# A change to a kernel

A Trainium2 kernel in raw Bass. Each change is traced through the code before it is run; then its result is given, and at the end why.

## The inputs

From the reference program:

~~~python
D_MODEL = 1024
BATCH = 1
SEQ = 512
DEPTH = 2
HEAD_DIM = 64
A_HEADS = 8
A_KV_HEADS = 2
B_GROUPS = ((128, 1), (512, 4), (2048, 16))
B_HEADS_PER_GROUP = 4
B_HEADS = len(B_GROUPS) * B_HEADS_PER_GROUP
GRID_W = 64
ROPE_THETA = 10000.0
Q_BLOCK = 128
N_EXPERTS = 16
N_GROUPS = 4
EXPERTS_PER_GROUP = N_EXPERTS // N_GROUPS
TOP_K = 2
D_EXPERT = 256
LN_EPS = 1e-5
RMS_EPS = 1e-6
DN_ALPHA = (2.0 * DEPTH) ** 0.25
DN_BETA = (8.0 * DEPTH) ** -0.25
A_Q = A_HEADS * HEAD_DIM
A_KV = A_KV_HEADS * HEAD_DIM
B_W = B_HEADS * HEAD_DIM
B_OUT = B_HEADS_PER_GROUP * HEAD_DIM
N_IN = A_Q + 2 * A_KV + 3 * B_W + 2 * D_MODEL
IN_SPLITS = (A_Q, A_Q + A_KV, A_Q + 2 * A_KV, A_Q + 2 * A_KV + B_W,
             A_Q + 2 * A_KV + 2 * B_W, A_Q + 2 * A_KV + 3 * B_W)
EPS = 1e-6
D_FF = 4 * D_MODEL
N_EVEN = (DEPTH + 1) // 2
N_ODD = DEPTH // 2
CHUNK = 128
BLOCK_Q = 128
REL_BUCKETS = 32
REL_MAX_DIST = 128
N_BIAS_HEADS = 8
SSD_D_INNER = D_MODEL
SSD_HEAD_DIM = 64
SSD_GROUPS = 4
def setup_inputs(seed=0):
    out = dict(first_inputs(seed))
    for name, value in second_inputs(seed + 1).items():
        if name != "x":
            out[name + "_2"] = value
    return out
def setup_inputs(seed=0):
    import zlib
    import numpy as np
    out = dict(_drawn_inputs(seed))
    spreads = {}
    factors = {'b_ada': 3.191,
     'q_norm_g': 8.0,
     'k_norm_g': 21.918,
     'router_bias': 2.669,
     'e_conv_b_2': 5.899,
     'e_D_2': 16.072,
     'o_sinks_2': 8.0}
    for name, (base, spread) in spreads.items():
        noise = np.random.default_rng([zlib.crc32(name.encode()), seed]).standard_normal(out[name].shape)
        drawn = base * np.exp(spread * noise) if base else spread * noise
        out[name] = jnp.asarray(drawn.astype(out[name].dtype))
    for name, factor in factors.items():
        out[name] = (out[name] * factor).astype(out[name].dtype)
    return out
~~~

## The kernel

This version passes the check below. Parts that the changes do not touch are left out, as marked.

~~~python
import itertools
import math
from contextlib import ExitStack, contextmanager
import numpy as np
import concourse.bass as bass
from concourse import mybir
F32 = mybir.dt.float32
F32R = mybir.dt.float32r
ALU = mybir.AluOpType
ACT = mybir.ActivationFunctionType
AX = mybir.AxisListType.X
P = 128
S = 512
NT = S // P
D = 1024
KD = D // P
# ... lines 17 to 23 left out
N_EXP, EPG, D_EXP = 16, 4, 256
SIDE = 128
BLOCKS = (2 * S + N_EXP * (P - 1)) // P
# ... lines 27 to 30 left out
HALF = 2048
# ... lines 32 to 34 left out
BIAS_W = 640
# ... lines 36 to 47 left out
def stage(nc, names):
    nc.reset_free_semaphores(sorted(nc.free_semaphores))
    with ExitStack() as c:
        sems = [c.enter_context(nc.semaphore(fresh(n))) for n in names.split()]
# ... lines 52 to 55 left out
        nc.multi_engine_barrier(nc.engines, sems_to_clear=range(nums[0], nums[-1] + 1))
def bcast(ap, axis, n):
    u = ap.unsqueeze(axis)
    return u.to_broadcast([n if i == axis else d for i, d in enumerate(u.shape)])
def chain(pe, out, lhs, rhs, ks, first=True, last=True):
    for i, k in enumerate(ks):
        mm = pe.matmul(out, lhs(k), rhs(k), start=first and i == 0, stop=last and i == len(ks) - 1)
# ... lines 63 to 73 left out
class Weights:
# ... lines 75 to 77 left out
        self.landed, (self.high, self.low, self.read) = sems[0:2], sems[2:5]
# ... lines 79 to 86 left out
    def split_high(self, act, u, i, dmas, words=HALF):
        act.wait_ge(self.landed[i], dmas)
        act.wait_ge(self.read, 2 * u + i + 1)
        self.k.nc.scalar.copy(self.k.parts[0][:, i, 0:words], self.k.ring[:, i, 0:words]).then_inc(self.high, 1)
    def start_low(self, pool):
        pool.nop().then_inc(self.low, 2)
    def split_low(self, pool, u, i, words=HALF):
        pool.wait_ge(self.high, 2 * u + i + 1)
        self.k.nc.gpsimd.tensor_tensor(self.k.parts[1][:, i, 0:words], self.k.ring[:, i, 0:words],
                                       self.k.parts[0][:, i, 0:words].bitcast(F32), ALU.subtract).then_inc(self.low, 1)
# ... lines 97 to 105 left out
    def low_ready(self, pe, u, i):
        pe.wait_ge(self.low, 2 * u + i + 3)
# ... lines 108 to 111 left out
    def part(self, a, i, kt, n):
        return self.k.parts[a][:, i, 0:kt * n].rearrange("p (k n) -> p k n", k=kt)
def pair_of(nc, c, name, shape, side=None):
    return tuple(c.enter_context(nc.sbuf_tensor(fresh(name + e), shape, F32R, side=side)) for e in ("_hi", "_lo"))
def constants():
# ... lines 117 to 151 left out
    hot = np.zeros((33, BIAS_W), f)
# ... lines 153 to 170 left out
class Core:
    def __init__(self, nc, c, A, K):
        self.nc, self.A, self.K = nc, A, K
        sb = lambda n, s: c.enter_context(nc.sbuf_tensor(fresh(n), s, F32))
        self.x = sb("x_res", [P, NT, D])
        self.ring = sb("ring", [P, 2, HALF])
        self.parts = tuple(c.enter_context(nc.sbuf_tensor(n, [P, 2, HALF], F32R)) for n in ("w_hi", "w_lo"))
        self.ident = sb("ident_sb", [P, P])
        self.mod = sb("mod", [P, 48])
        self.cond = sb("cond", [P, 2, KD])
        self.ps = c.enter_context(nc.psum_tensor("ps", [P, 8, 512], F32))
# ... lines 182 to 191 left out
        self.scratch = nc.dram_tensor("scratch", [4 * S * D], F32, kind="Internal").ap()
# ... lines 193 to 204 left out
    for part, others in ((0, (0, 1)), (1, (0,))):
# ... lines 206 to 213 left out
def feature_unit(k, pe, W, hT, u, b, before=None):
# ... lines 215 to 228 left out
def start_up(k, x_source, w, b):
    nc, A = k.nc, k.A
    with ExitStack() as c:
        craw = c.enter_context(nc.sbuf_tensor(fresh("craw"), [P, 2, KD], F32))
        slots = c.enter_context(nc.sbuf_tensor(fresh("first_slots"), [P, 4, KD, 512], F32))
        acc = c.enter_context(nc.sbuf_tensor(fresh("first_acc"), [P, 4, 512], F32))
        H = 8
        hot, rel = c.enter_context(nc.sbuf_tensor(fresh("hot"), [33, BIAS_W], F32)), c.enter_context(nc.sbuf_tensor(fresh("rel"), [33, H], F32))
# ... lines 237 to 298 left out
class SideColumns:
    NAMES = "cols0_landed cols1_landed cols_sum cols_step"
    COUNT = 12
    def __init__(self, k, c, sems, which, width):
        self.k, self.which, self.width = k, which, width
        self.landed, (self.sum, self.step) = sems[0:2], sems[2:4]
        self.slots = c.enter_context(k.nc.sbuf_tensor(fresh("cols_slots"), [P, 2, KD, width], F32))
        self.acc = c.enter_context(k.nc.sbuf_tensor(fresh("cols_acc"), [P, self.COUNT * width], F32))
# ... lines 307 to 311 left out
    def work(self, dve, s, i, round_, at):
        V, slot, acc, cond = self.k.nc.vector, self.slots[:, i], self.acc[:, bass.ds(at, self.width)], self.k.cond[:, self.which, :]
# ... lines 314 to 319 left out
class Handover:
    NAMES = ("row_landed rows_made row_out tile_done y_out half_sq y_sum y_root x_added x_sq x_root in_made turned high_out low_out "
             "gate_out hand_step")
    def __init__(self, k, c, sems, y, out, xn, junk, sums=None, gains=None, rows=None, whole=False, late_rows=None):
        sb = lambda name, s: c.enter_context(k.nc.sbuf_tensor(fresh(name), s, F32))
        self.k, self.y, self.out, self.xn, self.junk, self.sums, self.gains, self.whole = k, y, out, xn, junk, sums, gains, whole
# ... lines 326 to 335 left out
        ps = self.k.ps
# ... lines 337 to 406 left out
    def high(self, act, t):
# ... lines 408 to 419 left out
        V, y, x = self.k.nc.vector, self.y[:, t, :], self.k.x[:, t, :]
# ... lines 421 to 424 left out
    def modulate(self, dve, t, link):
        V, xn = self.k.nc.vector, self.xn[:, t % 2, :]
# ... lines 427 to 447 left out
def by_tile(k, pe, W, u, hand, src, kt):
    half = kt // 2
    wv = [[W.part(a, i, half, 512) for a in range(2)] for i in range(2)]
    def part(t, i):
        for a, others in ((0, (0, 1)), (1, (0,))):
            (W.low_ready if a else W.high_ready)(pe, u, i)
            for q in range(half):
                for o in others:
                    mm = pe.matmul(k.ps[:, 4 + t, :], src[o][:, half * i + q, t * P:(t + 1) * P], wv[i][a][:, q, :],
                                   start=i == 0 and a == 0 and q == 0 and o == 0, stop=i == 1 and a == 1 and q == half - 1)
        return mm
# ... lines 459 to 556 left out
class Heads:
    NAMES = "start_done gated sq_made ms_made rooted y_made turned high_out low_out head_step"
    def __init__(self, k, c, sems, src, out, nh, before=None, after=None, column=None, row=None, squares=None):
        sb = lambda name, s: c.enter_context(k.nc.sbuf_tensor(fresh(name), s, F32))
        self.k, self.src, self.out, self.nh, self.before, self.after, self.column, self.row = k, src, out, nh, before, after, column, row
# ... lines 562 to 593 left out
        V, y, m = self.k.nc.vector, self.src[:, t, :], self.ms[:, t, :]
# ... lines 595 to 599 left out
        ins = V.tensor_tensor(self.per_head(y), self.per_head(y), bcast(m, 2, D // self.nh), ALU.mult)
# ... lines 601 to 613 left out
    def high(self, act, t):
# ... lines 615 to 621 left out
    def low(self, dve, t):
        dve.wait_ge(self.high_out, t + 1)
        V, cols = self.k.nc.vector, slice(t * P, (t + 1) * P)
        lo, hi = self.out[1][:, :, cols], self.out[0][:, :, cols].bitcast(F32)
# ... lines 626 to 629 left out
def norm_projection(k, w, y, first, heads, ahead, next_ahead, hand_of=None):
    nc = k.nc
    half = KD // 2
    with ExitStack() as c:
# ... lines 634 to 638 left out
        y_done, row_in = sems[15:17]
        hand, mod = hand_of(c, sems[17:]) if hand_of is not None else (None, None)
        row = None
        if hand is not None:
            y_done = hand.y_out
# ... lines 644 to 678 left out
        def _(pe):
            pe.nop().then_inc(W.read, 2)
            wv = [[W.part(a, i, half, 512) for a in range(2)] for i in range(2)]
            def part(t, i):
                pe.wait_ge(H.high_out, t + 1)
                W.high_ready(pe, 0, i)
                for a, o in ((0, 0), (0, 1), (1, 0)):
                    if o:
                        pe.wait_ge(H.low_out, t + 1)
                    if a:
                        W.low_ready(pe, 0, i)
                    for q in range(half):
                        mm = pe.matmul(k.ps[:, t, :], out[o][:, half * i + q, t * P:(t + 1) * P], wv[i][a][:, q, :],
                                       start=i == 0 and a == 0 and o == 0 and q == 0, stop=i == 1 and a == 1 and q == half - 1)
                return mm
# ... lines 694 to 805 left out
class SidePieces:
# ... lines 807 to 809 left out
    def __init__(self, k, c, sems, which, src, dst, slots=4):
        self.n = slots
        self.k, self.which, self.src, self.dst = k, which, src, dst
        self.landed, self.stored, (self.used, self.step) = sems[0:4], sems[4:6], sems[6:8]
        self.slots = c.enter_context(k.nc.sbuf_tensor(fresh("pieces"), [P, self.n, self.ROWS, self.WIDTH], F32))
        self.acc = c.enter_context(k.nc.sbuf_tensor(fresh("piece_sums"), [P, 2, self.WIDTH], F32))
# ... lines 816 to 824 left out
    def work(self, dve, j):
        V, (s, r) = self.k.nc.vector, divmod(j, self.EACH)
        slot, acc, cond = self.slots[:, j % self.n], self.acc[:, s % 2, :], self.k.cond[:, self.which(s), :]
# ... lines 828 to 849 left out
        sb = lambda n_, s: c.enter_context(k.nc.sbuf_tensor(fresh(n_), s, F32))
# ... lines 851 to 879 left out
        V, k, n, nr, bcol, out = self.k.nc.vector, self.k, self.n, self.nr, self.bcol, self.out
# ... lines 881 to 892 left out
        sb = lambda n, s, t=F32: c.enter_context(k.nc.sbuf_tensor(fresh(n), s, t))
        self.k = k
        self.wr, self.wp = sb("wr", [P, KD, N_EXP]), pair_of(k.nc, c, "wr", [P, KD, N_EXP])
        self.rb, self.before = sb("rb", [P, N_EXP]), sb("before_sb", [P, 4, 4])
# ... lines 897 to 908 left out
        V = self.k.nc.vector
# ... lines 910 to 917 left out
def norm_to_hT(k, out, rms, eps, scale, shift, affine=None, store=None, src=None, mod=None, router=None, ahead=None, reload=None):
# ... lines 919 to 922 left out
    with ExitStack() as c:
        sb = lambda n, s: c.enter_context(nc.sbuf_tensor(fresh(n), s, F32))
        xn = k.ring[:].rearrange("p b n -> p (b n)").rearrange("p (t d) -> p t d", t=NT)
# ... lines 926 to 959 left out
        def _(dve):
# ... lines 961 to 1014 left out
            for q in range(KD):
                dve.wait_ge(high_out, q + 1)
                hi, lo = out[0][:, q, :].bitcast(F32), out[1][:, q, :]
# ... lines 1018 to 1105 left out
    U = len(plan)
# ... lines 1107 to 1109 left out
        sb = lambda n, s: c.enter_context(nc.sbuf_tensor(fresh(n), s, F32))
# ... lines 1111 to 1271 left out
def order_v0(k, v0c, v0):
    n = BG * (HD + 1)
    back = k.scratch[0:S * n]
# ... lines 1275 to 1291 left out
def attention(k, groups, loads=(), space=None, late=(), ahead=None, warm=12, round_at=None):
    nc = k.nc
    with ExitStack() as c:
        sb = lambda n, s: c.enter_context(nc.sbuf_tensor(fresh(n), s, F32))
# ... lines 1296 to 1366 left out
        def _(act):
# ... lines 1368 to 1391 left out
            for i in range(N + 1):
# ... lines 1393 to 1398 left out
                if v >= 0 and by_act[v]:
# ... lines 1400 to 1402 left out
                    nc.scalar.copy(pT[v % 2], k.ps[:, 2 + v % 2, :]).then_inc(t_act, 1)
# ... lines 1404 to 1462 left out
def branches(k, w_in, wa, wb, wo, hT, T, tail_of, sums, b, g1, g2, ahead, w_side):
# ... lines 1464 to 1468 left out
    with ExitStack() as c:
        sb = lambda n, s: c.enter_context(nc.sbuf_tensor(fresh(n), s, F32))
# ... lines 1471 to 1476 left out
        (block, *sems, gate_out, moved, rows_landed, rows_done, rows_out, f_in, f_done, ob_done, t_done, o_high, o_low,
# ... lines 1478 to 1484 left out
        U = [T["U0"][:], T["U12"][:, :, 0], T["U12"][:, :, 1]]
# ... lines 1486 to 1525 left out
        def _(act):
            def split(u, i):
                W.split_high(act, u, i, 16 * (u + 1) if u < 4 else 64 + 32 * (u - 3), 1536 if u >= 4 else HALF)
            def transposed_high(q):
                act.wait_ge(t_done, q + 1)
                nc.scalar.copy(oT[0][:, q, :], k.ps[:, q % 4, :]).then_inc(o_high, 1)
            act.nop().then_inc(W.high, 1)
# ... lines 1533 to 1548 left out
            for h in range(4):
                for m in (2 * h, 2 * h + 1):
                    act.wait_ge(pair_sum, m + 1)
                    nc.scalar.copy(mT[0][:, m, :], tmp[:, 0, m % 2, :]).then_inc(m_high, 1)
# ... lines 1553 to 1558 left out
        def _(pe):
# ... lines 1560 to 1569 left out
            def heads_a(i):
# ... lines 1571 to 1573 left out
                for q in range(4):
                    for t in range(NT):
                        mm = pe.transpose(k.ps[:, q, t * P:(t + 1) * P], T["oa"][:, t, q * P:(q + 1) * P], k.ident[:])
                    mm.then_inc(t_done, 1)
# ... lines 1578 to 1586 left out
            for q in range(2):
# ... lines 1588 to 1590 left out
                mm.then_inc(t_done, 1)
# ... lines 1592 to 1608 left out
        def _(dve):
# ... lines 1610 to 1651 left out
            def low_of(q):
                dve.wait_ge(o_high, q + 1)
                V.tensor_tensor(oT[1][:, q, :], k.ps[:, q % 4, :], oT[0][:, q, :].bitcast(F32), ALU.subtract).then_inc(o_low, 1)
# ... lines 1655 to 1661 left out
            def merge_low(m):
                dve.wait_ge(m_high, m + 1)
                V.tensor_tensor(mT[1][:, m, :], tmp[:, 0, m % 2, :], mT[0][:, m, :].bitcast(F32), ALU.subtract).then_inc(merged, 1)
# ... lines 1665 to 1680 left out
def out_projection(k, hT, wo, g1, affine, scale, shift, router, early, ahead):
    nc = k.nc
    with ExitStack() as c:
        sb = lambda n, s: c.enter_context(nc.sbuf_tensor(fresh(n), s, F32))
        more = pair_of(nc, c, "w_out_more", [P, 2, HALF])
        gb, xn, exact, tmp = sb("gb", [P, 2, D]), sb("x_normed", [P, 2, D]), sb("modulated", [P, 2, D]), sb("tmp_o", [P, 2, 512])
# ... lines 1687 to 1695 left out
        part = lambda n, a, i: (k.parts, more)[n][a][:, i, :]
# ... lines 1697 to 1714 left out
        def _(pe):
            def product_of(t, n):
                o = k.ps[:, 2 * t + n, :]
                w = [[part(n, a, i).rearrange("p (k n) -> p k n", k=4) for i in range(2)] for a in range(2)]
                for i in range(2):
                    pe.wait_ge(high, 2 * n + i + 1)
# ... lines 1721 to 1754 left out
        def _(act):
            def split_high(n, i):
                if n:
                    act.wait_ge(landed[i], 16)
                else:
                    act.wait_ge(k.ahead[i], ahead)
                nc.scalar.copy(part(n, 0, i), raw(n, i)).then_inc(high, 1)
# ... lines 1762 to 1770 left out
            def modulate(t):
# ... lines 1772 to 1780 left out
                nc.scalar.copy(hT[0][:, :, tile(t)], u).then_inc(high_out, 1)
            act.nop().then_inc(high, 1)
# ... lines 1783 to 1796 left out
        def _(dve):
            link = Link(dve, step)
            V = nc.vector
            def split_low(n, i):
                dve.wait_ge(high, 2 * n + i + 1)
                V.tensor_tensor(part(n, 1, i), raw(n, i), part(n, 0, i).bitcast(F32), ALU.subtract).then_inc(low, 1)
# ... lines 1803 to 1830 left out
            def low_part(t):
                if t in by_scalar:
                    dve.wait_ge(high_out, by_scalar.index(t) + 1)
                V.tensor_tensor(hT[1][:, :, tile(t)], in_blocks(t), hT[0][:, :, tile(t)].bitcast(F32), ALU.subtract).then_inc(low_out, 1)
# ... lines 1835 to 1873 left out
class BlockUnits:
# ... lines 1875 to 1880 left out
        self.place = {u: s for s, u in enumerate(self.order)}
    def read(self, kind, b):
        return self.place[kind, b] + 1
    def slot(self, s):
        return s % RAW
    def turn(self, s):
        return (s - RAW) // RAW + 1
    def previous(self, s):
# ... lines 1889 to 1895 stand in the diff
        self.k, self.wg, self.wu = k, wg, wu
        self.raw_sep, self.yb, self.xb = sb("raw_sep", [P, 2, HALF]), sb("y_block", [P, 2, D]), sb("x_block", [P, 2, D])
        self.units = BlockUnits()
    def first(self, s):
        return self.raw_sep[:, s, :] if s < 2 else (self.xb, self.yb)[s - 2][:].rearrange("p b n -> p (b n)")
# ... lines 1901 to 1905 left out
def moe(k, l, hT, wg, wu, wd, grow, router, early):
    nc = k.nc
    G = N_EXP // EPG
    U = BlockUnits()
    with ExitStack() as c:
# ... lines 1911 to 1917 stand in the diff
        sel = sb("sel_r", [P, NT * G, EPG])
        gt, eq = sb("gt_r", [P, NT * G, EPG, EPG]), sb("eq_r", [P, NT * G, EPG, EPG])
        top = sb("top_r", [P, NT * G, EPG])
        grp, gm, den = sb("grp_r", [P, NT, G]), sb("gm_r", [P, NT, G]), sb("den_r", [P, NT])
        nb, start, shift = sb("nb_r", [P, N_EXP]), sb("start_r", [P, N_EXP]), sb("shift_r", [P, N_EXP])
        slot = sb("slot_r", [P, NT, N_EXP])
        pick, total = sb("pick_r", [P, 2, NT]), sb("total_r", [P, NT])
        rows = sb("rows_r", [P, 2, NT], mybir.dt.int32)
        of_f, of = sb("of_f", [P, BLOCKS - N_EXP]), sb("of_r", [P, BLOCKS - N_EXP], mybir.dt.int32)
# ... lines 1927 to 1933 stand in the diff
        raw = lambda s: early.first(s) if s < RAW else raw_sep[:, U.slot(s), :] if U.slot(s) < 2 else k.ring[:, U.slot(s) - 2, :]
        def part(a, s):
            q = s % PARTS
            if q < 2:
# ... lines 1938 to 1951 stand in the diff
        NB = BLOCKS
        def low_ready(eng, s):
            eng.wait_ge(low_dve, s + 1)
        @block.sync
        def _(sp):
            expert = {b: b for b in range(N_EXP)}
            def x_rows(b):
                if b >= DIRECT + 2:
                    sp.wait_ge(t_done, b - 1)
                sp.dma_start(xb[:, b % 2, :], k.slots_x[b * P:(b + 1) * P, :]).then_inc(x_landed[b % 2], 16)
            for s, (kind, b) in enumerate(U.order):
                if s < RAW:
                    continue
# ... lines 1965 to 1970 stand in the diff
                if U.previous(s) is not None:
                    low_ready(sp, U.previous(s))
                if kind == "A" and N_EXP <= b + 1 < NB:
                    n = b + 1 - N_EXP
                    expert[b + 1] = bass.ds(sp.value_load(of[0:1, n:n + 1], min_val=0, max_val=N_EXP - 1), 1)
                e, dst, done = expert[b] if b >= N_EXP else slice(b, b + 1), raw(s), raw_landed[U.slot(s)]
                if kind == "C":
# ... lines 1978 to 1985 left out
        def _(pool):
            pool.wait_ge(rows_done, 1)
            for t in range(NT):
                pool.wait_ge(x_rows_out, t + 1)
                for i in range(2):
                    nc.gpsimd.indirect_dma_start(k.slots_x, bass.IndirectOffsetOnAxis(rows[:, i, t:t + 1], 0), xn[:, t, :], None).then_inc(scattered, 16)
            low_ready(pool, len(U.order) - 1)
            for i in range(2):
                pool.wait_ge(y_stored[i], 16 * ((NB + 1 - i) // 2))
# ... lines 1995 to 1999 left out
        def _(pe):
# ... lines 2001 to 2008 left out
            def rows_back(t):
                if t >= 2:
                    pe.wait_ge(x_rows_out, t - 1)
                for q in range(KD):
# ... lines 2013 to 2015 left out
                    if q == KD - 1:
                        mm.then_inc(back, 1)
# ... lines 2018 to 2029 left out
                mm = pe.matmul(k.ps[:, 3, (r + 1) * N_EXP:NT * N_EXP], ones[:], bcast(m[:, r, :], 1, NT - 1 - r), start=False, stop=r == NT - 2)
            mm.then_inc(ranked, 1)
# ... lines 2032 to 2050 stand in the diff
            def gate_up(b, kind, first, last):
                s, o = U.place[kind, b], k.ps[:, b % 2, :]
                pe.wait_ge(high, s + 1)
                for q in range(4):
                    for a in range(2):
                        mm = pe.matmul(o, xT[b % 2][a][:, q + (4 if last else 0), :], gu(0, s, q), start=first and q == 0 and a == 0, stop=False)
                low_ready(pe, s)
# ... lines 2058 to 2103 stand in the diff
                if s < RAW:
                    act.wait_ge(k.first_units, 128 * l + 128)
                else:
                    act.wait_ge(raw_landed[U.slot(s)], 32 * U.turn(s))
                if s >= PARTS:
                    act.wait_ge(unit_read, s - PARTS + 1)
                nc.scalar.copy(part(0, s), raw(s)).then_inc(high, 1)
            def features_high(b):
# ... lines 2112 to 2118 stand in the diff
            nc.scalar.activation(sT[:], k.ps[0:N_EXP, 0, :], ACT.Sigmoid).then_inc(score, 1)
            split_high(0)
            row_tile(0)
            split_high(1)
            row_tile(1)
            split_high(2)
# ... lines 2125 to 2145 stand in the diff
                if b + 1 < NB and U.place["B", b + 1] >= RAW:
                    split_high(U.place["B", b + 1])
                if NB - NT - 2 <= b < NB - 2:
                    x = k.x[:, b - (NB - NT - 2), :]
# ... lines 2150 to 2159 stand in the diff
        def _(dve):
            link = Link(dve, step)
            V = nc.vector
            V.tensor_copy(ident_r[:], k.ident[:]).then_inc(ident_done, 1)
            V.tensor_scalar(ones[:], k.ident[:], 0.0, 1.0, ALU.mult, ALU.add).then_inc(ones_done, 1)
# ... lines 2165 to 2168 left out
            def split_low(s):
                dve.wait_ge(high, s + 1)
                if s >= PARTS:
                    dve.wait_ge(unit_read, s - PARTS + 1)
                V.tensor_tensor(part(1, s), raw(s), part(0, s).bitcast(F32), ALU.subtract).then_inc(low_dve, 1)
# ... lines 2174 to 2202 left out
            link(V.scalar_tensor_tensor(shift[:], start[:], float(P), to_overflow, ALU.mult, ALU.add))
            link(V.tensor_scalar(slot[:], rank, P + 0.5, None, ALU.is_gt))
            link(V.tensor_tensor(slot[:], slot[:], bcast(shift[:], 1, NT), ALU.mult))
            link(V.tensor_tensor(slot[:], slot[:], rank, ALU.add))
            link(V.tensor_tensor(slot[:], slot[:], bcast(first_row, 1, NT), ALU.add))
            link(V.tensor_tensor(slot[:], slot[:], mask, ALU.mult))
            link(V.tensor_reduce(pick[:, 1, :], slot[:], AX, ALU.max))
# ... lines 2210 to 2218 stand in the diff
            link(V.tensor_tensor(fit, bcast(nb[0:1], 1, NO), bcast(overflow[0:1], 2, N_EXP), ALU.is_le))
            link(V.tensor_reduce(of_f[0:1], fit, AX, ALU.add))
            link(V.tensor_scalar(of_f[0:1], of_f[0:1], N_EXP - 1.0, None, ALU.min))
            V.tensor_copy(of[0:1], of_f[0:1]).then_inc(of_done, 1)
            link(V.tensor_tensor(slot[:], slot[:], bcast(pick[:, 1, :], 2, N_EXP), ALU.is_equal))
            link(V.tensor_tensor(slot[:], slot[:], mask, ALU.mult))
            link(V.tensor_tensor(mask, mask, slot[:], ALU.subtract))
            link(V.tensor_tensor(slot[:], slot[:], sc[:], ALU.mult))
            link(V.tensor_tensor(mask, mask, sc[:], ALU.mult))
            link(V.tensor_reduce(wts[:, 1, :], slot[:], AX, ALU.add))
            link(V.tensor_reduce(wts[:, 0, :], mask, AX, ALU.add))
# ... lines 2230 to 2262 stand in the diff
                    split_low(U.place["C", b])
                    dve.wait_ge(sg_done, b + 1)
# ... lines 2265 to 2270 stand in the diff
                dve.wait_ge(got[t], 32 * l + 32)
                for i in range(2):
                    src = k.ring[:, t // 2, (t % 2) * D:(t % 2 + 1) * D] if i == 0 else raw_sep[:, t // 2, (t % 2) * D:(t % 2 + 1) * D]
                    link(V.scalar_tensor_tensor(k.x[:, t, :], src, wts[:, i, t:t + 1], k.x[:, t, :], ALU.mult, ALU.add))
def first_layer(k, l, last_store):
    nc, A = k.nc, k.A
# ... lines 2277 to 2280 left out
        sb = lambda n, s: c.enter_context(nc.sbuf_tensor(fresh(n), s, F32))
# ... lines 2282 to 2454 left out
def conv_projection(k, w, hT, xbc, z, T, side_of, ahead):
    nc, A = k.nc, k.A
    plan = [(3072, SSD_HEADS, "few")] + [(1024 + 512 * s, 512, "xbc") for s in range(4)] + [(512 * s, 512, "z") for s in range(2)]
    U = len(plan)
    until = (2, 4, 6, 8, 10, 11, 12)
    pieces = [range(a, b) for a, b in zip((0,) + until, until)]
    with ExitStack() as c:
        sb = lambda n, s: c.enter_context(nc.sbuf_tensor(fresh(n), s, F32))
# ... lines 2463 to 2467 left out
        (block, *sems, free_act, free_dve, in_landed, par_landed, small_t, dt_out, taps_out, first_tap, conv_done, silu_done, t_done, t_out,
# ... lines 2469 to 2504 left out
        def _(pe):
            def small_ones(i):
# ... lines 2507 to 2512 left out
                pe.transpose(k.ps[:, 2, 0:80], raw[:], k.ident[0:80, 0:80]).then_inc(small_t, 1)
# ... lines 2514 to 2524 left out
            def token_major(bank, q0):
                for q in range(q0, q0 + 4):
                    for t in range(NT):
                        mm = pe.transpose(k.ps[:, bank + q - q0, t * P:(t + 1) * P], xbc[:, q, 3 + t * P:3 + (t + 1) * P], k.ident[:])
                    mm.then_inc(t_done, 1)
# ... lines 2530 to 2564 left out
        def _(act):
# ... lines 2566 to 2572 left out
            def token_major(bank, q0):
                for q in range(q0, q0 + 4):
                    act.wait_ge(t_done, q + 1)
                    dst = T["xh"][:, :, q * P:(q + 1) * P] if q < 8 else T["Bt"][:, :, q - 8, :]
                    nc.scalar.copy(dst, k.ps[:, bank + q - q0, :].rearrange("p (t n) -> p t n", t=NT)).then_inc(t_out, 1)
# ... lines 2578 to 2591 left out
            for u in range(1, U + 1):
# ... lines 2593 to 2600 left out
                if u == 2:
                    act.wait_ge(small_t, 1)
                    nc.scalar.copy(dt[:], k.ps[:, 1, 0:NT * SSD_HEADS].rearrange("p (t h) -> p t h", t=NT)).then_inc(dt_out, 1)
# ... lines 2604 to 2634 left out
        def _(dve):
# ... lines 2636 to 2659 left out
            def sums_to_factors():
# ... lines 2661 to 2666 left out
                V.tensor_tensor(dte[:], etot[:], cs[:], ALU.subtract).then_inc(sums_out, 1)
# ... lines 2668 to 2699 left out
def mlp(k, w1, w2, hT, y, ahead, side_of=None, mod=None, next_ahead=None, store=None):
    nc = k.nc
    with ExitStack() as c:
# ... lines 2703 to 2707 left out
        C = 4
        sb = lambda name, s: c.enter_context(nc.sbuf_tensor(fresh(name), s, F32))
        side = SideColumns(k, c, sems[22:], 1, 256) if side_of is not None else None
        xn, junk = sb("x_normed", [P, 2, D]), sb("squares", [P, 2, 512])
        gains = side.slots[:].rearrange("p a b n -> p (a b n)")[:, 0:2 * D].rearrange("p (a d) -> p a d", a=2) if side is not None else None
        hand = Handover(k, c, sems[5:22], y, hT if side is not None else None, xn, junk, side.acc[:] if side is not None else None, gains)
        @block.sync
        def _(sp):
# ... lines 2716 to 2731 left out
            if side is not None:
                sp.wait_ge(W.low, 8 * C + 2)
# ... lines 2734 to 2740 left out
        def _(act):
            act.nop().then_inc(W.high, 2)
# ... lines 2743 to 2837 left out
        sb = lambda n, s: c.enter_context(nc.sbuf_tensor(fresh(n), s, F32))
# ... lines 2839 to 2845 left out
        (block, front, seg_done, dec_done, m_done, back, y_out, x_made, xd_done, aged, st_done, skip_done, step) = c.enter_context(stage(
            nc, "front seg_done dec_done m_done back y_out x_made xd_done aged st_done skip_done step"))
# ... lines 2848 to 2977 left out
        sb = lambda n, s: c.enter_context(nc.sbuf_tensor(fresh(n), s, F32))
# ... lines 2979 to 3086 left out
    nc, A = k.nc, k.A
# ... lines 3088 to 3106 left out
        sb = lambda n, s: c.enter_context(nc.sbuf_tensor(fresh(n), s, F32))
# ... lines 3108 to 3126 left out
def retention(k, T, y, next_ahead, ahead):
    nc = k.nc
    H = RET_HEADS
    with ExitStack() as c:
        sb = lambda n, s: c.enter_context(nc.sbuf_tensor(fresh(n), s, F32))
# ... lines 3132 to 3134 left out
        block, in_landed, front, s_done, back, y_out, st_done, step = c.enter_context(
# ... lines 3136 to 3194 left out
    nc, A = k.nc, k.A
# ... lines 3196 to 3198 left out
    U = len(plan)
# ... lines 3200 to 3202 left out
        sb = lambda n, s: c.enter_context(nc.sbuf_tensor(fresh(n), s, F32))
# ... lines 3204 to 3362 left out
    nc, A = k.nc, k.A
# ... lines 3364 to 3366 left out
        sb = lambda n, s: m.enter_context(nc.sbuf_tensor(fresh(n), s, F32))
# ... lines 3368 to 3408 left out
    nc, A = k.nc, k.A
    mid = k.scratch[2 * S * D:3 * S * D]
    with ExitStack() as c:
        sb = lambda n, s: c.enter_context(nc.sbuf_tensor(fresh(n), s, F32))
# ... lines 3413 to 3471 left out
~~~

## The check

Each version is built for the chip and then run in the instruction-level simulator with its race detector on. The run must end, and the outputs must be finite and agree with the reference within bounds. A version can fail by a data race, a semaphore race, a deadlock, NaN or inf, wrong values, a read of memory that it has not written, or a refusal by the build. The simulator fills memory that was never written with NaN and refuses most reads of bytes that still belong to an earlier tile.

## Change 1, to the kernel above

~~~diff
--- before.py
+++ after.py
@@ -1889,7 +1889,7 @@
         return None if s in (6, 7) else s - RAW
     def halves(self, s):
         return self.order[s][1], slice(0, 4) if self.order[s][0] == "A" else slice(4, 8)
-RAW, PARTS, DIRECT = 4, 6, 2
+RAW, PARTS, DIRECT = 4, 6, 1
 class ExpertBuffers:
     def __init__(self, k, c, wg, wu):
         sb = lambda n, s: c.enter_context(k.nc.sbuf_tensor(fresh(n), s, F32))
@@ -1911,7 +1911,7 @@
         sb = lambda n, s, t=F32: c.enter_context(nc.sbuf_tensor(fresh(n), s, t))
         rb, before, first_of, tri = router.rb, router.before, router.first_of, router.tri
         more_rows, overflow, first_row, to_overflow, place = (router.steps[:, a:b] for a, b in ((0, 3), (3, 10), (10, 26), (26, 42), (42, 42 + P)))
-        hot = sb("hot_r", [P, DIRECT, NT, P])
+        hot = sb("hot_r", [P, NT, P])
         ones, tri_r, ident_r = (sb(n, [P, P], F32R) for n in ("ones_r", "tri_r", "ident_r"))
         chosen = sb("chosen_r", [P, NT * N_EXP], F32R)
         sc, sT = sb("sc_r", [P, NT, N_EXP]), sb("sT_r", [N_EXP, S])
@@ -1927,7 +1927,8 @@
         wts = sb("wts_r", [P, 2, NT])
         xb, yb, raw_sep = early.xb, early.yb, early.raw_sep
         xT = [pair_of(nc, c, "xT", [P, KD, P]) for _ in range(2)]
-        sg, act_t = sb("sg", [P, 2, D_EXP]), sb("act_t", [P, 2, D_EXP])
+        sg_act = sb("sg_act", [P, 4, D_EXP])
+        sg, act_t, picked = sg_act[:, 0:2, :], sg_act[:, 2:4, :], sg_act[:].rearrange("p b n -> p (b n)")
         aT = [pair_of(nc, c, "aT", [P, 2, P]) for _ in range(2)]
         more = pair_of(nc, c, "w_more", [P, 2, HALF])
         xn = k.ring[:].rearrange("p b n -> p (b n)").rearrange("p (t d) -> p t d", t=NT)
@@ -1938,14 +1939,13 @@
                 return k.parts[a][:, q, :]
             return more[a][:, q - 2, :] if q < 4 else hT[a][:, 4 * (q - 4):4 * (q - 3), :].rearrange("p k n -> p (k n)")
         features = lambda ap: ap[:].rearrange("p (b q) n -> p b (q n)", b=2)
-        x_bank = lambda b: 5 if b == 1 else 2
         back_banks = lambda t: k.ps[:, 5:7, :] if t % 2 == 0 else k.ps[:, 0:2, :]
         gu = lambda a, s, kk: part(a, s).rearrange("p (g k n) -> p g k n", g=2, k=4)[:, :, kk, :]
         (block, ones_done, ident_done, score, score_t, mask_done, ranked, rows_done, of_done,
-         raw0, raw1, raw2, raw3, x0_landed, x1_landed, high, low_dve, unit_read, t_done, xh_done, xs_done, back, x_rows_out, hot_done, x_scaled,
+         raw0, raw1, raw2, raw3, x0_landed, x1_landed, high, low_dve, unit_read, t_done, xh_done, xs_done, back, x_rows_out, hot_done, pick_done, picked_out, x_scaled,
          sg_done, act_done, at_done, ah_done, al_done, y_done, y0_stored, y1_stored, step) = c.enter_context(
             stage(nc, "ones_done ident_done score score_t mask_done ranked rows_done of_done "
-                      "raw0 raw1 raw2 raw3 x0_landed x1_landed high low_dve unit_read t_done xh_done xs_done back x_rows_out hot_done x_scaled "
+                      "raw0 raw1 raw2 raw3 x0_landed x1_landed high low_dve unit_read t_done xh_done xs_done back x_rows_out hot_done pick_done picked_out x_scaled "
                       "sg_done act_done at_done ah_done al_done y_done y0_stored y1_stored step"))
         raw_landed, x_landed, y_stored = (raw0, raw1, raw2, raw3), (x0_landed, x1_landed), (y0_stored, y1_stored)
         scattered, *got = k.row_moves
@@ -1965,6 +1965,7 @@
                 if s == RAW + 2:
                     sp.wait_ge(scattered, 128 * l + 128)
                     low_ready(sp, 2)
+                    sp.wait_ge(pick_done, 1)
                     x_rows(DIRECT)
                     x_rows(DIRECT + 1)
                     sp.wait_ge(of_done, 1)
@@ -2032,19 +2033,20 @@
             rows_back(2)
             rows_back(3)
             keep_busy(6)
-            def pick_features(b):
-                if b == 0:
-                    pe.wait_ge(hot_done, 1)
-                    pe.wait_ge(x_rows_out, NT)
-                for q in range(KD):
-                    o = k.ps[:, x_bank(b) + q // 4, (q % 4) * P:(q % 4 + 1) * P]
+            def pick_rows():
+                pe.wait_ge(hot_done, 1)
+                for n in range(2):
                     for t in range(NT):
-                        mm = pe.matmul(o, xn[:, t, :].rearrange("p (f k) -> p k f", k=KD)[:, q, :], hot[:, b, t, :], start=t == 0, stop=t == NT - 1)
-                mm.then_inc(t_done, 1)
+                        pe.wait_ge(x_rows_out, max(t + 1, 3))
+                        mm = pe.matmul(k.ps[:, 5 + n, :], hot[:, t, :], xn[:, t, n * 512:(n + 1) * 512], start=t == 0, stop=t == NT - 1)
+                mm.then_inc(pick_done, 1)
             def to_features(b):
-                pe.wait_ge(x_landed[b % 2], 16 * ((b - DIRECT) // 2) + 16)
-                pe.wait_ge(xs_done, b)
-                v = xb[:, b % 2, :].rearrange("p (f k) -> p k f", k=KD)
+                if b < DIRECT:
+                    pe.wait_ge(picked_out, 1)
+                else:
+                    pe.wait_ge(x_landed[b % 2], 16 * ((b - DIRECT) // 2) + 16)
+                    pe.wait_ge(xs_done, b)
+                v = (picked if b < DIRECT else xb[:, b % 2, :]).rearrange("p (f k) -> p k f", k=KD)
                 for q in range(KD):
                     mm = pe.transpose(k.ps[:, 2 + q // 4, (q % 4) * P:(q % 4 + 1) * P], v[:, q, :], k.ident[:])
                 mm.then_inc(t_done, 1)
@@ -2058,46 +2060,57 @@
                 for q in range(4):
                     mm = pe.matmul(o, xT[b % 2][0][:, q + (4 if last else 0), :], gu(1, s, q), start=False, stop=last and q == 3)
                 return mm
-            for b in range(DIRECT):
-                pick_features(b)
-            for b in range(NB + 1):
-                v = b - 1
-                if DIRECT <= b < NB - 1:
+            def act_back(v):
+                pe.wait_ge(act_done, v + 1)
+                if v >= 1:
+                    pe.wait_ge(al_done, v)
+                av = act_t[:, v % 2, :].rearrange("p (n f) -> p f n", f=2)
+                for f in range(2):
+                    mm = pe.transpose(k.ps[:, 4, (2 * (v % 2) + f) * P:(2 * (v % 2) + f + 1) * P], av[:, f, :], k.ident[:])
+                mm.then_inc(at_done, 1)
+            def down(v):
+                s = U.place["C", v]
+                pe.wait_ge(ah_done, v + 1)
+                pe.wait_ge(al_done, v + 1)
+                pe.wait_ge(high, s + 1)
+                if v >= 1:
+                    pe.wait_ge(y_done, v)
+                w = [part(a, s).rearrange("p (f n) -> p f n", f=2) for a in range(2)]
+                for n in range(2):
+                    for f in range(2):
+                        for a in range(2):
+                            pe.matmul(k.ps[:, 5 + n, :], aT[v % 2][a][:, f, :], w[0][:, f, n * 512:(n + 1) * 512], start=f == 0 and a == 0, stop=False)
+                low_ready(pe, s)
+                for n in range(2):
+                    for f in range(2):
+                        mm = pe.matmul(k.ps[:, 5 + n, :], aT[v % 2][0][:, f, :], w[1][:, f, n * 512:(n + 1) * 512], start=False, stop=f == 1)
+                mm.then_inc(unit_read, 1)
+            def first_half(b):
+                pe.wait_ge(xs_done, b + 1)
+                if b >= 2:
+                    pe.wait_ge(act_done, b - 1)
+                gate_up(b, "A", True, False).then_inc(unit_read, 1)
+            def second_half(b):
+                gate_up(b, "B", False, True).then_inc(unit_read, 1)
+            pick_rows()
+            to_features(0)
+            first_half(0)
+            second_half(0)
+            act_back(0)
+            to_features(1)
+            first_half(1)
+            second_half(1)
+            to_features(2)
+            down(0)
+            for b in range(2, NB + 1):
+                if b < NB - 1:
                     to_features(b + 1)
                 if b < NB:
-                    pe.wait_ge(xs_done, b + 1)
-                    if b >= 2:
-                        pe.wait_ge(act_done, b - 1)
-                    gate_up(b, "A", True, False).then_inc(unit_read, 1)
-                if v >= 0:
-                    pe.wait_ge(act_done, v + 1)
-                    if v >= 1:
-                        pe.wait_ge(al_done, v)
-                    av = act_t[:, v % 2, :].rearrange("p (n f) -> p f n", f=2)
-                    for f in range(2):
-                        mm = pe.transpose(k.ps[:, 4, (2 * (v % 2) + f) * P:(2 * (v % 2) + f + 1) * P], av[:, f, :], k.ident[:])
-                    mm.then_inc(at_done, 1)
+                    first_half(b)
+                act_back(b - 1)
                 if b < NB:
-                    gate_up(b, "B", False, True).then_inc(unit_read, 1)
-                if b == DIRECT - 1:
-                    to_features(b + 1)
-                if v >= 0:
-                    s = U.place["C", v]
-                    pe.wait_ge(ah_done, v + 1)
-                    pe.wait_ge(al_done, v + 1)
-                    pe.wait_ge(high, s + 1)
-                    if v >= 1:
-                        pe.wait_ge(y_done, v)
-                    w = [part(a, s).rearrange("p (f n) -> p f n", f=2) for a in range(2)]
-                    for n in range(2):
-                        for f in range(2):
-                            for a in range(2):
-                                pe.matmul(k.ps[:, 5 + n, :], aT[v % 2][a][:, f, :], w[0][:, f, n * 512:(n + 1) * 512], start=f == 0 and a == 0, stop=False)
-                    low_ready(pe, s)
-                    for n in range(2):
-                        for f in range(2):
-                            mm = pe.matmul(k.ps[:, 5 + n, :], aT[v % 2][0][:, f, :], w[1][:, f, n * 512:(n + 1) * 512], start=False, stop=f == 1)
-                    mm.then_inc(unit_read, 1)
+                    second_half(b)
+                down(b - 1)
         @block.scalar
         def _(act):
             def split_high(s):
@@ -2112,7 +2125,7 @@
                 act.wait_ge(t_done, b + 1)
                 if b >= 2:
                     act.wait_ge(unit_read, U.read("B", b - 2))
-                nc.scalar.copy(features(xT[b % 2][0]), k.ps[:, x_bank(b):x_bank(b) + 2, :]).then_inc(xh_done, 1)
+                nc.scalar.copy(features(xT[b % 2][0]), k.ps[:, 2:4, :]).then_inc(xh_done, 1)
             def row_tile(t):
                 act.wait_ge(back, t + 1)
                 nc.scalar.copy(xn[:, t, :].rearrange("p (b n) -> p b n", b=2), back_banks(t)).then_inc(x_rows_out, 1)
@@ -2125,21 +2138,22 @@
             row_tile(2)
             split_high(3)
             row_tile(3)
-            for b in range(DIRECT):
-                features_high(b)
+            act.wait_ge(pick_done, 1)
+            nc.scalar.copy(picked.rearrange("p (b n) -> p b n", b=2), k.ps[:, 5:7, :]).then_inc(picked_out, 1)
+            features_high(0)
             for b in range(NB + 1):
                 v = b - 1
-                if DIRECT <= b < NB - 1:
+                if 2 <= b < NB - 1:
                     features_high(b + 1)
-                if b + 1 < NB and U.place["A", b + 1] >= RAW:
+                if 2 <= b and b + 1 < NB:
                     split_high(U.place["A", b + 1])
                 if v >= 0:
                     act.wait_ge(at_done, v + 1)
                     if v >= 2:
                         act.wait_ge(unit_read, U.read("C", v - 2))
                     nc.scalar.copy(aT[v % 2][0][:].rearrange("p f n -> p (f n)"), k.ps[:, 4, 256 * (v % 2):256 * (v % 2 + 1)]).then_inc(ah_done, 1)
-                if b == DIRECT - 1:
-                    features_high(b + 1)
+                if b == 1:
+                    features_high(1)
                 if b >= 2:
                     act.wait_ge(y_done, b - 1)
                     act.dma_start(k.slots_y[(b - 2) * P:(b - 1) * P, :], yb[:, b % 2, :]).then_inc(y_stored[b % 2], 16)
@@ -2150,10 +2164,14 @@
                     nc.scalar.activation(x, x, ACT.Identity, scale=ALPHA).then_inc(x_scaled, 1)
                 if b < NB:
                     split_high(U.place["C", b])
+                    if b == 0:
+                        split_high(U.place["A", 2])
                     act.wait_ge(unit_read, U.read("B", b))
                     if b >= 2:
                         act.wait_ge(act_done, b - 1)
                     nc.scalar.activation(sg[:, b % 2, :], k.ps[:, b % 2, 0:D_EXP], ACT.Silu).then_inc(sg_done, 1)
+                if b == 1:
+                    features_high(2)
             act.wait_ge(y_done, NB)
             act.dma_start(k.slots_y[(NB - 1) * P:NB * P, :], yb[:, (NB - 1) % 2, :]).then_inc(y_stored[(NB - 1) % 2], 16)
         @block.vector
@@ -2210,9 +2228,7 @@
             link(V.tensor_reduce(total[:], slot[:], AX, ALU.add))
             link(V.tensor_tensor(pick[:, 0, :], total[:], pick[:, 1, :], ALU.subtract))
             V.tensor_scalar(rows[:], pick[:], -1.0, None, ALU.add).then_inc(rows_done, 1)
-            for b in range(DIRECT):
-                ins = V.scalar_tensor_tensor(hot[:, b], bcast(slot[:, :, b], 2, P), -float(P * b), bcast(place, 1, NT), ALU.add, ALU.is_equal)
-            ins.then_inc(hot_done, 1)
+            V.tensor_tensor(hot[:], bcast(slot[:, :, 0], 2, P), bcast(place, 1, NT), ALU.is_equal).then_inc(hot_done, 1)
             NO = NB - N_EXP
             link(V.tensor_tensor(nb[:], nb[:], start[:], ALU.add))
             fit = eq[0:1].rearrange("p a b c -> p (a b c)")[:, 0:NO * N_EXP].rearrange("p (b e) -> p b e", e=N_EXP)
@@ -2230,33 +2246,32 @@
             def split_x(b):
                 dve.wait_ge(xh_done, b + 1)
                 hi, lo = xT[b % 2]
-                V.tensor_tensor(features(lo), k.ps[:, x_bank(b):x_bank(b) + 2, :], features(hi).bitcast(F32), ALU.subtract).then_inc(xs_done, 1)
+                V.tensor_tensor(features(lo), k.ps[:, 2:4, :], features(hi).bitcast(F32), ALU.subtract).then_inc(xs_done, 1)
             def scaled_rows(v):
                 dve.wait_ge(unit_read, U.read("C", v))
                 if v >= 2:
                     dve.wait_ge(y_stored[v % 2], 16 * (v // 2))
                 V.tensor_tensor(yb[:, v % 2, :].rearrange("p (b n) -> p b n", b=2), k.ps[:, 5:7, :], grow[:].rearrange("p (b n) -> p b n", b=2),
                                 ALU.mult).then_inc(y_done, 1)
-            split_low(0)
-            split_low(1)
-            for b in range(DIRECT):
-                split_x(b)
-            split_low(2)
+            for s in range(3):
+                split_low(s)
+            split_x(0)
             split_low(3)
             for b in range(NB + 1):
                 v = b - 1
                 if b >= 2:
                     scaled_rows(b - 2)
-                if DIRECT <= b < NB - 1:
+                if 2 <= b < NB - 1:
                     split_x(b + 1)
-                if b + 1 < NB and U.place["A", b + 1] >= RAW:
+                if 2 <= b and b + 1 < NB:
                     split_low(U.place["A", b + 1])
                 if v >= 0:
                     dve.wait_ge(ah_done, v + 1)
                     hi, lo = (aT[v % 2][a][:].rearrange("p f n -> p (f n)") for a in range(2))
                     V.tensor_tensor(lo, k.ps[:, 4, 256 * (v % 2):256 * (v % 2 + 1)], hi.bitcast(F32), ALU.subtract).then_inc(al_done, 1)
-                if b == DIRECT - 1:
-                    split_x(b + 1)
+                if b == 1:
+                    split_x(1)
+                    split_low(U.place["A", 2])
                 if b + 1 < NB and U.place["B", b + 1] >= RAW:
                     split_low(U.place["B", b + 1])
                 if b < NB:
@@ -2265,6 +2280,8 @@
                     if b >= 2:
                         dve.wait_ge(at_done, b - 1)
                     V.tensor_tensor(act_t[:, b % 2, :], k.ps[:, b % 2, D_EXP:2 * D_EXP], sg[:, b % 2, :], ALU.mult).then_inc(act_done, 1)
+                if b == 1:
+                    split_x(2)
             scaled_rows(NB - 1)
             dve.wait_ge(x_scaled, NT)
             for t in range(NT):
~~~

### Trace

1. Hunks in order.
 - `DIRECT` 2→1.
 - `hot` becomes [P, NT, P].
 - `sg`, `act_t` and the new `picked` become views of one `sg_act` [P, 4, 256].
 - `x_bank` is removed, and `pick_done` and `picked_out` are added.
 - SP gains `wait_ge(pick_done, 1)` at unit 6.
 - PE: `pick_rows` writes banks 5 and 6, `to_features` also serves block 0 from `picked`, and the block loop is peeled.
 - ACT: banks become 2:4, a copy into `picked` is added, and A2's split and features 1 and 2 move.
 - DVE: one `hot` compare, and the split order moves.

2. Names and shapes. Both lists read `hot_done pick_done picked_out x_scaled`, so the unpacking lines up. `sg_act` holds 4·256 = 1024 words = D, so `picked` is [P, 1024]. The copy's operands are [P, 2, 512] on both sides. `hot` shrinks by 2 KiB per partition and `sg_act` equals the two old tensors, so space is no concern.

3. The compare. Formerly `slot + (-P*b) == place`; at b=0 the constant is 0, so `is_equal(slot[:, :, 0], place)` is the same test. Both views broadcast to [P, NT, P]. All rank reads from bank 3 precede it through `link`, so `hot_done` also frees bank 3 for `to_features(0)`.

4. The picked product. `hot[:, t, :]` is stationary [token, row] and `xn[:, t, n*512:...]` is moving with 512 columns, so each output is one fp32 bank and each bank has its own start flag. The result is row-major. Transposing `v[:, q, :]` under "p (f k) -> p k f" gives [f, row], which the old product of `xn` blocks with `hot` gave. Operand dtypes stay F32.

5. Are banks 5 and 6 free? `back_banks(2)` is 5:7 and is read by `row_tile(2)`, whose increment is x_rows_out 3; `max(t + 1, 3)` waits for it. Banks 0 and 1 from `row_tile(3)` are freed by the t=3 wait for 4, ahead of `first_half(0)`. The next writer of 5 and 6 is `down(0)`, which waits `ah_done` 1; ACT issues that after copying `picked`, on its strict FIFO.

6. Does the overlap of `picked` with `sg` and `act_t` bite? ACT writes `sg[:, 0]` after `unit_read` ≥ 2. That increment sits on B0's last matmul, behind block 0's transposes, and the Trainium skill's TensorE page has matmuls completing in program order. DVE writes `act_t[:, 0]` after `sg_done` 1, so it is ordered through the same chain. The halves at index 1 come later still.

7. Ring reuse. `xn` fills the ring; unit 6 is the first DMA into it. Formerly DVE's `split_low(2)` stood behind `split_x(0)` and `split_x(1)`, so `low_ready(sp, 2)` covered the PE reads. Now `split_low(2)` comes earlier and that cover is gone. The added `sp.wait_ge(pick_done, 1)` replaces it, since `pick_rows` is now the last PE reader of `xn`. Pool's reads are covered by `scattered`.

8. `xb`: its first contents are unit 2, freed by `low_ready(sp, 2)`. Loads 1 and 2 go to halves 1 and 0. `to_features(1)` waits x_landed[1] ≥ 16, b=2 waits x_landed[0] ≥ 16, and b=3 waits x_landed[1] ≥ 32. The load for b=3 waits `t_done` 2, which means the transposes of block 1 are done. The later calls of `x_rows` are among lines left out, as is what fills unused rows of `slots_x`; block 1 now depends on both.

9. Unit order. Old splits and reads imply A0 B0 A1 B1 C0 A2 B2 C1 A3 B3 C2, places 0 to 10. New PE increments: A0, B0, A1, B1, C0 (5), A2 (6), B2 (7), C1 (8): equal to place + 1. ACT high: 0..3, then 4 and 5 at b=0, 6 and 7 at b=1, 8 at b=2. DVE low: 0,1,2,3, then 4 at b=0, 5,6,7 at b=1, 8 at b=2. Both are in order, with no duplicate of A2 because the loop's guard is `2 <= b`.

10. Can the early trips block?
 - ACT waits `pick_done`, which needs `hot_done` and four row tiles; all precede it.
 - Features 0 leads to xh_done 1, `split_x(0)` and xs_done 1. DVE's three low splits before that need high 3 only.
 - A0 and B0 run. ACT splits units 4 and 5, whose DMAs need low of 0 and 1. Then `sg_done` 1 and act_done 1 follow.
 - `act_back(0)` gives at_done 1, then ah_done and al_done.
 - `to_features(1)` needs loads that SP issues after `scattered`, low 3 and `pick_done`. Features 1 gives xs_done 2, then A1 and B1.
 - `to_features(2)` needs only xs_done 2 and its load, so `t_done` 3 arrives.
 - ACT splits 6 and 7 (unit_read ≥ 1 and ≥ 2), does Silu 1 after unit_read 4, then features 2.
 - DVE does low 5, 6, 7, act_done 2 and `split_x(2)`, which gives xs_done 3.
 Nothing in this chain waits on a later item.

11. Middle trip b=2. `to_features(3)` waits xs_done 3, `first_half(2)` waits act_done 1, and `act_back(1)` waits act_done 2 and al_done 1 (bank 4). `second_half(2)` and `down(1)` with y_done 1 follow. DVE's `scaled_rows(0)` needs unit_read 5, already given. ACT's `features_high(3)` waits unit_read 4 before overwriting xT[1]. `features_high(2)` outside the loop head still waits B0's 2 before xT[0]. `split_high` of unit 10 needs unit_read 5.

12. Last trips, NB = 3056 // 128 = 23. At b=21 `to_features(22)`; at b=22 none; at b=23 only `act_back(22)` and `down(22)`. ACT and DVE guards `b < NB - 1` match: features 3 to 22 under the guard, 0, 1 and 2 outside it. Every block appears once.

13. Parts 4 and 5 are in `hT`. Units 4 and 5 now split earlier relative to block 1's work. `hT`'s readers shown by the row-back path finish before `back` 4, which `row_tile(3)` waited for; DVE writes the low part after `high`. Old block 1 read `xn`, not `hT`, so no reader was lost.

14. Weighing: the riskiest new access is the DMA over the ring while `pick_rows` may read `xn`, closed by `sp.wait_ge(pick_done, 1)`; next is the `sg_act` overlay, closed by `unit_read` ≥ 2. What remains is the unseen placement of later `x_rows` calls and the unused rows of block 1, neither of which printed lines show to be wrong. The forecast is that the version passes.

Verdict before the run: it passes the check (chance of passing: 82 in 100).

### Result

The version passed the check.

## Why change 1 passed

A near version failed with a data race:

~~~text
RaceCondition: Single-core race (core 0)
WRITE(ring_1) without proper synchronization with prior op READ(ring_1) which is PE instruction #2179, but this WRITE is only synchronized with PE instructions through #2172. The current op is SDMA packets on HWDGE queue of SP (qSPDynamicHW) engines 0,1,2,3,4,5,6,7,8,9,10,11,12,13,14,15 (#160 on engine 0).
Prior Instruction I-5407 :  PE Matmult wait:S[x_rows_out_260]>=3 out=[dt.float32@ps_set+2560:[[4096, 128], [1, 512]]] in=[dt.float32@ring_1_set:[[4096, 128], [1, 512]], dt.float32@hot_r_204_set:[[512, 128], [1, 128]]] start_tensor_calc=True stop_tensor_calc=False tile_size=(128, 128) tile_position=(0, 0) 
[cut]
~~~

From that version to this one:

~~~diff
--- before.py
+++ after.py
@@ -1966,4 +1966,5 @@
                     sp.wait_ge(scattered, 128 * l + 128)
                     low_ready(sp, 2)
+                    sp.wait_ge(pick_done, 1)
                     x_rows(DIRECT)
                     x_rows(DIRECT + 1)
~~~

The weakest place is the reuse of the ring. `xn` is a view of `k.ring`, and `pick_rows` on PE reads it. SP's unit 6 has slot 2, so it is the first load into `k.ring[:, 0, :]`, and `U.previous(6)` is None.

Before change 1, DVE ran `split_low(2)` only after `split_x(0)` and `split_x(1)`. Their chain through `xh_done` and `t_done` covered both `pick_features` calls, so `low_ready(sp, 2)` protected the ring. Change 1 issues three low splits before `split_x(0)`. Low count 3 therefore no longer says anything about `pick_rows`, and `scattered` covers only Pool's reads.

`sp.wait_ge(pick_done, 1)` restores the order: the increment sits on the last matmul of `pick_rows`, and PE matmuls complete in program order.

The near version differs only by lacking this wait. Its message names an SDMA write on `qSPDynamicHW` against a PE read of `ring_1` with `hot_r_204`, waiting `x_rows_out_260` >= 3 and writing at `ps_set+2560`. That is the n=0, t=0 matmul of `pick_rows` into bank 5. The write was synchronized with PE only through #2172, short of #2179. The DMA is likely unit 6's load, as the message does not name its line. The deciding rule, that a write must be ordered after the earlier read, is in the message; the missing cover is in the code.

The trace in hindsight. The forecast was right. Step 7 decided it: it saw that `low_ready(sp, 2)` had lost its cover and that `pick_done` supplies it, which is the near version's race exactly. The steps that carry the forecast hold. The last clause of step 8 is too wide: block 1 is loaded by the printed `x_rows(DIRECT)` at unit 6, so it depends on the rows of `slots_x` but not on the later calls of `x_rows`. The counts hold on recount: units 4 to 8 split in order, `x_landed` waits of 16, 16 and 32, and 3056 // 128 = 23 blocks. Step 8 left open the unseen later calls of `x_rows` and the unused rows of `slots_x` for block 1; the pass settles both for the check, not for the chip. Step 13 rests partly on left-out lines about the readers of `hT`, and step 3 on the unprinted definition of `rank`.

To carry over. When a change moves a low split ahead of work that reads a buffer due for reuse, list what each DMA wait on that split's count used to imply, and check that a wait that covers the last reader, on its own semaphore or through a chain, replaces what is lost.
